# A change to a kernel

A Trainium2 kernel in Tile. Each change is traced through the code before it is run; then its result is given, and at the end why.

## The inputs

From the reference program:

~~~python
D_MODEL = 1024
BATCH = 1
SEQ = 1024
DEPTH = 1
D_FF = 2816
CONV_K = 4
CHUNK = 64
EPS = 1e-6
GDN_HEADS = 8
GDN_HEAD_DIM = 128
GDN_W = GDN_HEADS * GDN_HEAD_DIM
SSM_HEADS = 16
SSM_HEAD_DIM = 64
SSM_GROUPS = 2
SSM_STATE = 128
SSM_W = SSM_HEADS * SSM_HEAD_DIM
SSM_BC_W = 2 * SSM_GROUPS * SSM_STATE
MIX_W = GDN_W + SSM_W
IN_W = 4 * GDN_W + 2 * GDN_HEADS + 2 * SSM_W + SSM_BC_W + SSM_HEADS
DT_MIN = 0.001
DT_MAX = 0.1
A_MIN = 1.0
A_MAX = 16.0
kernel_name = "hybrid_gdn_mamba2_macaron"
_drawn_inputs = setup_inputs
def setup_inputs(seed: int = 0) -> dict:
    key = jax.random.key(seed)
    ks = jax.random.split(key, 23)
    f32 = jnp.float32
    def dense(k, shape, fan_in):
        return jax.random.normal(k, shape, f32) * (fan_in ** -0.5)
    def gain(k, shape):
        return 1.0 + 0.02 * jax.random.normal(k, shape, f32)
    def dt_bias(k, n):
        dt = jnp.exp(jax.random.uniform(k, (DEPTH, n), f32, math.log(DT_MIN), math.log(DT_MAX)))
        return dt + jnp.log(-jnp.expm1(-dt))
    def a_log(k, n):
        return jnp.log(jax.random.uniform(k, (DEPTH, n), f32, A_MIN, A_MAX))
    return {
        "x": jax.random.normal(ks[0], (BATCH, SEQ, D_MODEL), f32),
        "ffn1_norm": gain(ks[1], (DEPTH, D_MODEL)),
        "ffn1_w_gate": dense(ks[2], (DEPTH, D_MODEL, D_FF), D_MODEL),
        "ffn1_w_up": dense(ks[3], (DEPTH, D_MODEL, D_FF), D_MODEL),
        "ffn1_w_down": dense(ks[4], (DEPTH, D_FF, D_MODEL), D_FF),
        "mix_norm": gain(ks[5], (DEPTH, D_MODEL)),
        "w_in": dense(ks[6], (DEPTH, D_MODEL, IN_W), D_MODEL),
        "gdn_conv_w": dense(ks[7], (DEPTH, CONV_K, 3 * GDN_W), CONV_K),
        "gdn_a_log": a_log(ks[8], GDN_HEADS),
        "gdn_dt_bias": dt_bias(ks[9], GDN_HEADS),
        "gdn_norm_w": gain(ks[10], (DEPTH, GDN_HEAD_DIM)),
        "ssm_conv_w": dense(ks[11], (DEPTH, CONV_K, SSM_W + SSM_BC_W), CONV_K),
        "ssm_conv_b": 0.02 * jax.random.normal(ks[12], (DEPTH, SSM_W + SSM_BC_W), f32),
        "ssm_a_log": a_log(ks[13], SSM_HEADS),
        "ssm_dt_bias": dt_bias(ks[14], SSM_HEADS),
        "ssm_d": 1.0 + 0.1 * jax.random.normal(ks[15], (DEPTH, SSM_HEADS), f32),
        "ssm_norm_w": gain(ks[16], (DEPTH, SSM_W)),
        "w_out": dense(ks[17], (DEPTH, MIX_W, D_MODEL), MIX_W),
        "ffn2_norm": gain(ks[18], (DEPTH, D_MODEL)),
        "ffn2_w_gate": dense(ks[19], (DEPTH, D_MODEL, D_FF), D_MODEL),
        "ffn2_w_up": dense(ks[20], (DEPTH, D_MODEL, D_FF), D_MODEL),
        "ffn2_w_down": dense(ks[21], (DEPTH, D_FF, D_MODEL), D_FF),
        "final_norm": gain(ks[22], (D_MODEL,)),
    }
def setup_inputs(seed=0):
    import zlib
    import numpy as np
    out = dict(_drawn_inputs(seed))
    spreads = {}
    factors = {'ffn1_norm': 5.068,
     'mix_norm': 2.769,
     'gdn_norm_w': 53.665,
     'ssm_conv_b': 19.326,
     'ssm_norm_w': 119.6,
     'ffn2_norm': 28.744,
     'final_norm': 22.579,
     'ssm_d': 39.44}
    for name, (base, spread) in spreads.items():
        noise = np.random.default_rng([zlib.crc32(name.encode()), seed]).standard_normal(out[name].shape)
        drawn = base * np.exp(spread * noise) if base else spread * noise
        out[name] = jnp.asarray(drawn.astype(out[name].dtype))
    for name, factor in factors.items():
        out[name] = (out[name] * factor).astype(out[name].dtype)
    return out
~~~

## The kernel

This version passes the check below. Parts that the changes do not touch are left out, as marked.

~~~python
from contextlib import ExitStack
import numpy as np
import concourse.bacc as bacc
import concourse.bass as bass
import concourse.tile as tile
from concourse import bass_utils, mybir
from concourse._compat import with_exitstack
from concourse.masks import make_identity
F32 = mybir.dt.float32
F32R = mybir.dt.float32r
I32 = mybir.dt.int32
BF16 = mybir.dt.bfloat16
# ... lines 13 to 16 left out
DRAM = bass.MemoryType.DRAM
P = 128
L = 1024
D = 1024
NB = L // P
NK = D // P
D_FF = 2816
NF2 = D_FF // 256
EPS = 1e-6
GH = 8
SH = 16
NG = GH + SH
# ... lines 29 to 40 left out
    gdn_conv_w, gdn_a_log, gdn_dt_bias, gdn_norm_w,
    ssm_conv_w, ssm_conv_b, ssm_a_log, ssm_dt_bias, ssm_d, ssm_norm_w, w_out,
    ffn2_norm, ffn2_w_gate, ffn2_w_up, ffn2_w_down, final_norm, out,
):
    nc = tc.nc
    V, A, G, T = nc.vector, nc.scalar, nc.gpsimd, nc.tensor
    ps = ctx.enter_context(tc.tile_pool(name="ps", bufs=1, space=PSUM))
    dram = ctx.enter_context(tc.tile_pool(name="dram", bufs=1, space=DRAM))
    const = ctx.enter_context(tc.tile_pool(name="const", bufs=1))
    wp = ctx.enter_context(tc.tile_pool(name="wp", bufs=2))
    ha = ctx.enter_context(tc.tile_pool(name="ha", bufs=1, reuse_waits="tile"))
    PS_BUFS = {"pj": 3, "mx": 2, "sc": 2, "oo": 1}
    def psum(tag):
        return ps.tile([P, 512], F32, name="ps_" + tag, tag=tag, bufs=PS_BUFS[tag])
    x_v = x[0].rearrange("(b p) d -> p b d", p=P)
    out_v = out[0].rearrange("(b p) d -> p b d", p=P)
    x_scr = dram.tile([P, NB, D], F32, name="x_scr")
# ... lines 58 to 64 stand in the diff
    G.memset(triu, 1.0)
    G.affine_select(out=triu, in_=triu, compare_op=ALU.is_ge, fill=0.0, base=0,
                    pattern=[[1, P]], channel_multiplier=-1)
    ones = const.tile([P, P], F32, name="ones")
    G.memset(ones, 1.0)
    cols = const.tile([P, 96 + 48 + 12 + 9 + 24], F32, name="cols")
    cw_g = cols[:, 0:96].rearrange("p (t c) -> p t c", t=4)
    cw_s = cols[:, 96:144].rearrange("p (t c) -> p t c", t=4)
    cb_s = cols[:, 144:156]
    nw = cols[:, 156:165]
    nrm = [cols[:, 165 + 8 * i:173 + 8 * i] for i in range(3)]
    def load_cols(pool):
        st = pool.tile([96, P], F32, name="colst", tag="q")
        st2 = pool.tile([93, P], F32, name="colst2", tag="q")
        nc.sync.dma_start(out=st, in_=gdn_conv_w[0].rearrange("t (c p) -> (t c) p", p=P))
        nc.sync.dma_start(out=st2[0:48], in_=ssm_conv_w[0].rearrange("t (c p) -> (t c) p", p=P))
# ... lines 81 to 85 left out
        pc = psum("mx")
        T.transpose(pc[:, 0:96], st, ident[0:96, 0:96])
        T.transpose(pc[:, 96:189], st2, ident[0:93, 0:93])
        V.tensor_copy(cols, pc[:, 0:189])
    def rsqrt_into(pool, y, v, tag):
        n = v.shape[1]
        V.tensor_scalar(out=y.bitcast(I32), in0=v.bitcast(I32), scalar1=-0.5,
                        scalar2=1597463007.0, op0=ALU.mult, op1=ALU.add)
        t = pool.tile([P, n], F32, name="rs_t", tag=tag)
        for _ in range(3):
            V.scalar_tensor_tensor(out=t, in0=y, scalar=-0.5, in1=v, op0=ALU.mult, op1=ALU.mult)
            V.tensor_tensor(out=t, in0=t, in1=y, op=ALU.mult)
            V.scalar_tensor_tensor(out=y, in0=t, scalar=1.5, in1=y, op0=ALU.add, op1=ALU.mult)
    def mm3(o, wh, wl, mh, ml, first, last):
        T.matmul(o, lhsT=wh, rhs=mh, start=first, stop=False)
        T.matmul(o, lhsT=wh, rhs=ml, start=False, stop=False)
        T.matmul(o, lhsT=wl, rhs=mh, start=False, stop=last)
    def wsplit(pool, st, tag):
        sh = list(st.shape)
        hi = pool.tile(sh, F32R, name="whi" + tag, tag="whi" + tag)
        lo = pool.tile(sh, F32R, name="wlo" + tag, tag="wlo" + tag)
        for j in range(2):
            if sh[1] < NK:
                n = sh[1] // 2
                sl = (slice(None), slice(j * n, (j + 1) * n))
            else:
                sl = (slice(None), slice(None), slice(j * P, (j + 1) * P))
            A.copy(out=hi[sl], in_=st[sl])
            V.tensor_tensor(out=lo[sl], in0=st[sl], in1=hi[sl].bitcast(F32), op=ALU.subtract)
        return hi, lo
    def load_cols_w(w, c0, c1=None):
        st = wp.tile([P, NK, 256], F32, name="wst", tag="wst")
        wv = w.rearrange("(k p) c -> p k c", p=P)
        if c1 is None:
# ... lines 120 to 123 left out
        return wsplit(wp, st, "")
    def load_rows_w(pool, w, r0, tag):
        st = wp.tile([P, 2, D], F32, name="wst", tag="wst")
# ... lines 127 to 131 left out
    def rms_stats(pool, xt, b0, nb, junk):
        ss = pool.tile([P, nb], F32, name="ss")
        for i in range(nb):
            A.activation(out=junk, in_=xt[b0 + i], func=AF.Square, accum_out=ss[:, i:i + 1])
        v = pool.tile([P, nb], F32, name="ssv")
        V.tensor_scalar(out=v, in0=ss, scalar1=1.0 / D, scalar2=EPS, op0=ALU.mult, op1=ALU.add)
# ... lines 138 to 140 left out
    def normalise(half, pool, xt, tags=None, jtag=None):
        junk = (pool.tile([P, D], BF16, name="junk", tag="q") if jtag is None else
                ha.tile([P, D], BF16, name="junk", tag=jtag))
        r = rms_stats(pool, xt, half * 4, 4, junk)
        xns = []
        for i in range(4):
            xin = xt[half * 4 + i]
            if tags is None:
# ... lines 149 to 153 left out
            if i % 2 == 0:
                A.mul(out=xn, in_=xin, mul=r[:, i:i + 1])
            else:
                V.tensor_scalar(out=xn, in0=xin, scalar1=r[:, i:i + 1], scalar2=None, op0=ALU.mult)
            xns.append(xn)
        return xns
    def transposed(xns, k):
        pt = psum("sc")
# ... lines 162 to 166 left out
        return ([ha.tile([P, 2, L], F32R, name="hhi", tag=f"h{i}") for i in range(4)],
                [ha.tile([P, 2, L], F32R, name="hlo", tag=f"h{i + 4}") for i in range(4)])
    def hsl(h, k, s):
        return h[k // 2][:, k % 2, s]
    def norm_ht(half, xns, wcol, hhi, hlo):
        ts = slice(half * 512, (half + 1) * 512)
        for k in range(NK):
            pt = transposed(xns, k)
# ... lines 175 to 178 left out
        A.copy(out=hi, in_=src)
        V.tensor_tensor(out=lo, in0=src, in1=hi.bitcast(F32), op=ALU.subtract)
# ... lines 181 to 205 left out
            t = pool.tile([P, 512], F32, name="bs", tag="q")
# ... lines 207 to 222 left out
        raw = wp.tile([P, NK, 256], F32, name="wst", tag="wst")
        nc.sync.dma_start(out=raw, in_=w.rearrange("(k p) c -> p k c", p=P)[:, :, p * 256:(p + 1) * 256])
        return raw
    def a_ops(pool, *prods):
        hi = wp.tile([P, 4, 4, P], F32R, name="ah", tag="whi")
        lo = wp.tile([P, 4, 4, P], F32R, name="al", tag="wlo")
# ... lines 229 to 260 left out
        for st in ops:
# ... lines 262 to 323 left out
    def hid_load(pool, scr, g):
        th, tl = (("b0", "b1"), ("b2", "b3"))[g % 2]
        hh = hbp[0].tile([P, 2, L], F32R, name="hid_h", tag=th)
        hl = hbp[0].tile([P, 2, L], F32R, name="hid_l", tag=tl)
        for half in range(2):
            ts = slice(half * 512, (half + 1) * 512)
            for j in range(2):
                t = pool.tile([P, 512], F32, name="hd", tag="q")
# ... lines 332 to 334 left out
    def down_all(pool, xt, x_src, w_down, scr, start, before_last, last_tags, done):
        cnt = [0]
        def tile_(tags, b, dh, parts, new=False):
            bs, ds = slice(b * P, (b + 1) * P), slice(dh * 512, (dh + 1) * 512)
# ... lines 339 to 357 left out
                st = wp.tile([P, 2, D], F32, name="wst", tag="wst")
# ... lines 359 to 371 left out
                    tile_(("mx", "sc", "mx", "sc", "oo"), b, dh, [cur], g == 0)
        last = hid_load(pool, scr, NF2 - 1), load_rows_w(wp, w_down, (NF2 - 1) * 256, "")
# ... lines 374 to 380 left out
    for un in range(4):
        if un % 2 == 0:
            w_seq.append((COL_B + un // 2 * P, COL_C + un // 2 * P))
        w_seq.append((COL_XS + un * 256, None))
        w_seq.append((COL_SZ + un * 256, None))
    for h in range(GH):
        w_seq.append((COL_Q + h * P, COL_K + h * P))
        w_seq.append((COL_V + h * P, COL_GZ + h * P))
    w_ready = []
    def prefetch():
        if w_seq:
            w_ready.append(load_cols_w(win, *w_seq.pop(0)))
    def next_w():
        w = w_ready.pop(0)
        prefetch()
        return w
    gates_w = []
    def load_gates_w():
        gw = wp.tile([P, NK, 64], F32R, name="gw", tag="wst")
        gates_w.append(gw)
        st = wp.tile([P, NK, 32], F32, name="gst", tag="wst")
# ... lines 402 to 404 left out
        A.copy(out=gw[:, :, 0:32], in_=st)
        V.tensor_tensor(out=gw[:, :, 32:64], in0=st, in1=gw[:, :, 0:32].bitcast(F32), op=ALU.subtract)
    def ffn_pools(c):
        hbp[:] = [c.enter_context(tc.tile_pool(name="hb", bufs=1, reuse_waits="tile"))]
        return c.enter_context(tc.tile_pool(name="np", bufs=1, reuse_waits="tile"))
    class NormPool:
        def __init__(self, pool):
            self.pool = pool
        def tile(self, shape, dt, name, tag=None, bufs=None):
            tag = tag or name
            return self.pool.tile(shape, dt, name=name, tag=tag, bufs=bufs or (4 if tag == "q" else 2))
    def gate_up_phase(n, npool, H, w_gate, w_up, w_down, raws, ops):
        start = []
        def tail_hid():
            start.append([hid_load(npool, hid_scr[n], 0)])
        def tail_w():
            start[0].append(load_rows_w(wp, w_down, 0, ""))
        with tc.tile_pool(name=f"work{n}", bufs=1, side="right", reuse_waits="tile") as work:
            gate_up_all(npool, H, w_gate, w_up, hid_scr[n], raws, ops, work, [tail_hid, tail_w])
        return start
    with ExitStack() as c1:
        npool = NormPool(ffn_pools(c1))
        H = {}
        with tc.tile_pool(name="x1", bufs=1, side="right", reuse_waits="tile") as xp:
# ... lines 429 to 433 left out
            raws.append(a_load(ffn1_w_up[0], 0))
# ... lines 435 to 444 left out
        xp = c1.enter_context(tc.tile_pool(name="x1b", bufs=1, side="right", reuse_waits="tile"))
        xt = blocks(xp, "xtb")
        h2 = []
        def norm_mix(b):
            nc.sync.dma_start(out=x_scr[:, b], in_=xt[b])
            if b == 5:
                norm_ht(0, normalise(0, npool, xt), nrm[1], *h2)
            elif b == NB - 1:
                norm_ht(1, normalise(1, npool, xt, ("b0", "b1")), nrm[1], *h2)
        def before_last():
            load_gates_w()
            prefetch()
            h2.extend(new_ht())
        down_all(npool, xt, x_v, ffn1_w_down[0], hid_scr[0], start, before_last, ("mx", "mx", "oo"), norm_mix)
        hhi, hlo = h2
    cm = ExitStack()
    gp = cm.enter_context(tc.tile_pool(name="gates", bufs=1, reuse_waits="tile"))
    def proj_half(hi, lo, j, half):
        cs = slice(j * P, (j + 1) * P)
        ts = slice(half * 512, (half + 1) * 512)
        p = psum("pj")
# ... lines 466 to 481 stand in the diff
        for half in range(2):
            if between is not None:
                between(half)
            p = proj_half(*w, j, half)
            A.copy(out=pre[:, 3 + half * 512:3 + (half + 1) * 512], in_=p)
            A.mul(out=dst[:, half * 512:(half + 1) * 512], in_=p, mul=cw[:, 3, c:c + 1])
        for t in range(3):
            V.scalar_tensor_tensor(out=dst, in0=pre[:, t:t + L], scalar=cw[:, t, c:c + 1], in1=dst,
                                   op0=ALU.mult, op1=ALU.add)
        if bias is None:
            A.activation(out=dst, in_=dst, func=AF.Silu)
        else:
            A.activation(out=dst, in_=dst, func=AF.Silu, bias=bias)
    beta = gp.tile([P, NB, GH], F32, name="beta")
    dtn = gp.tile([P, NB, SH], F32, name="dtn")
    ngc = gp.tile([P, NB, NG], F32, name="ngc")
# ... lines 498 to 507 stand in the diff
    with tc.tile_pool(name="gtmp", bufs=1, side="right", reuse_waits="tile") as tp:
        bias = tp.tile([P, NG], F32, name="gbias")
        nc.sync.dma_start(out=bias[:, 0:GH], in_=gdn_dt_bias[0].partition_broadcast(P))
        nc.sync.dma_start(out=bias[:, GH:NG], in_=ssm_dt_bias[0].partition_broadcast(P))
        alog = tp.tile([P, NG], F32, name="alog")
        gw = gates_w[0]
        nc.sync.dma_start(out=alog[:, 0:GH], in_=gdn_a_log[0].partition_broadcast(P))
        nc.sync.dma_start(out=alog[:, GH:NG], in_=ssm_a_log[0].partition_broadcast(P))
        gsb = gp.tile([64, L], F32, name="gsb", tag="xst", bufs=2)
        def gate_proj(half):
            ts = slice(half * 512, (half + 1) * 512)
            p = psum("pj")
            for k in range(NK):
                T.matmul(p[0:64], lhsT=gw[:, k], rhs=hsl(hhi, k, ts), start=(k == 0), stop=False)
                T.matmul(p[0:64], lhsT=gw[:, k], rhs=hsl(hlo, k, ts), start=False, stop=(k == NK - 1))
            A.copy(out=gsb[:, ts], in_=p[0:64])
        wa = next_w()
        bt = gp.tile([P, L], F32, name="bt", tag="xst", bufs=2)
        conv_silu(s1, wa, 0, cw_s, 8, bt, bias=cb_s[:, 8:9], between=gate_proj)
        pt = psum("mx")
        for b in range(NB):
            T.transpose(pt[:, b * 64:(b + 1) * 64], gsb[:, b * P:(b + 1) * P], ident[0:64, 0:64])
        ptv = pt.rearrange("p (b c) -> p b c", c=64)
        glo = tp.tile([P, NB, 32], F32, name="glo", tag="q")
        A.copy(out=glo, in_=ptv[:, :, 32:64])
        gt = tp.tile([P, NB, 32], F32, name="gt")
        V.tensor_tensor(out=gt, in0=ptv[:, :, 0:32], in1=glo, op=ALU.add)
        e1 = tp.tile([P, NB, GH], F32, name="e1")
        A.activation(out=e1, in_=gt[:, :, 0:GH], func=AF.Exp, scale=-1.0)
        V.tensor_scalar(out=e1, in0=e1, scalar1=1.0, scalar2=None, op0=ALU.add)
        V.reciprocal(out=beta, in_=e1)
        av = tp.tile([P, NB, NG], F32, name="av")
        V.tensor_tensor(out=av, in0=gt[:, :, GH:32],
                        in1=bias.unsqueeze(1).to_broadcast([P, NB, NG]), op=ALU.add)
        sp = tp.tile([P, NB, NG], F32, name="sp")
        s = tp.tile([P, NB, NG], F32, name="s")
        s2 = tp.tile([P, NB, NG], F32, name="s2")
        q = tp.tile([P, NB, NG], F32, name="q")
        V.scalar_tensor_tensor(out=s, in0=av, scalar=-1.0, in1=av, op0=ALU.mult, op1=ALU.max)
        A.activation(out=s, in_=s, func=AF.Exp, scale=-1.0)
        V.tensor_scalar(out=s2, in0=s, scalar1=2.0, scalar2=None, op0=ALU.add)
        V.reciprocal(out=s2, in_=s2)
        V.tensor_tensor(out=s, in0=s, in1=s2, op=ALU.mult)
        V.tensor_tensor(out=s2, in0=s, in1=s, op=ALU.mult)
        V.tensor_scalar(out=q, in0=s2, scalar1=1.0 / 17.0, scalar2=None, op0=ALU.mult)
        for c in (15, 13, 11, 9, 7, 5, 3):
            V.scalar_tensor_tensor(out=q, in0=q, scalar=1.0 / c, in1=s2, op0=ALU.add, op1=ALU.mult)
        V.scalar_tensor_tensor(out=q, in0=q, scalar=1.0, in1=s, op0=ALU.add, op1=ALU.mult)
        V.tensor_scalar(out=sp, in0=av, scalar1=0.0, scalar2=None, op0=ALU.max)
        V.scalar_tensor_tensor(out=sp, in0=q, scalar=2.0, in1=sp, op0=ALU.mult, op1=ALU.add)
        V.tensor_copy(dtn, sp[:, :, GH:NG])
        A.activation(out=alog, in_=alog, func=AF.Exp)
        g = tp.tile([P, NB, NG], F32, name="g", tag="s")
        V.scalar_tensor_tensor(out=g, in0=sp, scalar=-1.0,
                               in1=alog.unsqueeze(1).to_broadcast([P, NB, NG]),
                               op0=ALU.mult, op1=ALU.mult)
        gf = g.rearrange("p b h -> p (b h)")
        pc = psum("mx")
        T.matmul(pc[:, 0:192], lhsT=triu, rhs=gf, start=True, stop=True)
        T.matmul(pc[:, 256:448], lhsT=ones, rhs=gf, start=True, stop=True)
        gc = tp.tile([P, NB, NG], F32, name="gc", tag="s2")
        gcf = gc.rearrange("p b h -> p (b h)")
        V.tensor_copy(gcf, pc[:, 0:192])
        V.tensor_scalar(out=ngc, in0=gc, scalar1=-1.0, scalar2=None, op0=ALU.mult)
        A.activation(out=egt.rearrange("p b h -> p (b h)"), in_=pc[:, 256:448], func=AF.Exp)
        V.tensor_tensor(out=wend.rearrange("p b h -> p (b h)"), in0=pc[:, 256:448], in1=gcf,
                        op=ALU.subtract)
# ... lines 575 to 581 stand in the diff
            pr = psum("mx")
            for i in range(4):
                T.transpose(pr[0:NG, i * P:(i + 1) * P], gc[:, half * 4 + i, :], ident)
            A.copy(out=grow[:, half * 512:(half + 1) * 512], in_=pr[0:NG])
        nc.sync.dma_start(out=g_scr, in_=grow)
# ... lines 587 to 593 stand in the diff
        if un % 2 == 0:
            if grp > 0:
                wa = next_w()
                bt = gp.tile([P, L], F32, name="bt", tag="xst", bufs=2)
                conv_silu(s1, wa, 0, cw_s, 8 + grp, bt, bias=cb_s[:, 8 + grp:9 + grp])
            ct = s1.tile([P, L], F32, name="ct")
            conv_silu(s1, wa, 1, cw_s, 10 + grp, ct, bias=cb_s[:, 10 + grp:11 + grp])
            bn = s1.tile([P, NB, P], F32, name="bn")
            cbt = s1.tile([P, NB, P], F32, name="cbt")
            for half in range(2):
                hb = slice(half * 4, (half + 1) * 4)
                pt = psum("mx")
                for i in range(4):
                    b = half * 4 + i
                    T.transpose(pt[:, i * P:(i + 1) * P], bt[:, b * P:(b + 1) * P], ident)
                A.copy(out=bn[:, hb], in_=pt.rearrange("p (i c) -> p i c", i=4))
                pt = psum("mx")
                for i in range(4):
                    bs = slice((half * 4 + i) * P, (half * 4 + i + 1) * P)
                    T.matmul(pt[:, i * P:(i + 1) * P], lhsT=bt[:, bs], rhs=ct[:, bs], start=True, stop=True)
                A.copy(out=cbt[:, hb], in_=pt.rearrange("p (i c) -> p i c", i=4))
# ... lines 615 to 630 stand in the diff
                for j in range(2):
# ... lines 632 to 652 stand in the diff
                for j in range(2):
                    A.activation(out=md[:, i, j], in_=md[:, i, j], func=AF.Exp,
                                 bias=ngc[:, b + j, hh:hh + 1])
# ... lines 656 to 688 stand in the diff
                    for i in range(4):
                        hh = GH + 4 * un + i
                        A.mul(out=sn[:, i * 64:(i + 1) * 64], in_=st[:, i * 64:(i + 1) * 64],
# ... lines 692 to 706 stand in the diff
    cs_.close()
    pools = []
# ... lines 709 to 747 stand in the diff
        out_bufs.append([ha.tile([P, 2, D], F32, name="xa", tag=f"h{i}") for i in range(4)])
        out_bufs.append([ha.tile([P, 2, L], F32R, name="mtt", tag=f"h{i + 4}") for i in range(4)])
        ready0.append(group_prep(0))
    with ExitStack() as cg:
        g1 = cg.enter_context(tc.tile_pool(name="gdn1", bufs=1, reuse_waits="tile"))
        g2 = cg.enter_context(tc.tile_pool(name="gdn2", bufs=2, reuse_waits="tile"))
        for h in range(GH):
            hl = h % 2
            qt = gp.tile([P, L], F32, name="qt", tag="xst", bufs=2)
            kt = g2.tile([P, L], F32, name="kt", bufs=3)
            vt_ = g1.tile([P, L], F32, name="vt_")
            wa = next_w()
            conv_silu(g1, wa, 0, cw_g, h, qt)
            conv_silu(g1, wa, 1, cw_g, 8 + h, kt)
            wa = next_w()
            conv_silu(g1, wa, 0, cw_g, 16 + h, vt_)
            zc = g1.tile([P, L], F32, name="zc")
            for half in range(2):
                A.activation(out=zc[:, half * 512:(half + 1) * 512], in_=proj_half(*wa, 1, half),
                             func=AF.Silu)
            nc.sync.dma_start(out=z_scr[h], in_=zc)
            if h == GH - 1:
                out_start()
            qe = g2.tile([P, L], F32, name="qe")
            dt = g2.tile([P, NB, P], F32, name="dt")
            nc.sync.dma_start(out=dt, in_=g_scr[h].rearrange("(b t) -> b t", b=NB).partition_broadcast(P))
            A.activation(out=qe, in_=dt.rearrange("p b t -> p (b t)"), func=AF.Exp)
            causal(dt, (NB,))
            for b in range(NB):
                A.activation(out=dt[:, b], in_=dt[:, b], func=AF.Exp, bias=ngc[:, b, h:h + 1])
# ... lines 778 to 781 left out
            for b0 in range(0, NB, 2):
                pg = psum("mx")
                b2 = slice(b0, b0 + 2)
                for i in range(2):
                    bs = slice((b0 + i) * P, (b0 + i + 1) * P)
                    T.matmul(pg[:, i * 256:i * 256 + P], lhsT=kt[:, bs], rhs=kt[:, bs], start=True, stop=True)
                    T.matmul(pg[:, i * 256 + P:(i + 1) * 256], lhsT=kt[:, bs], rhs=qt[:, bs],
                             start=True, stop=True)
                    jd = g1.tile([P, P], BF16, name="jd")
                    V.scalar_tensor_tensor(out=jd, in0=pg[:, i * 256:i * 256 + P], scalar=1.0, in1=ident,
                                           op0=ALU.mult, op1=ALU.mult,
                                           accum_out=tk[:, b0 + i:b0 + i + 1])
                V.tensor_scalar(out=tk[:, b2], in0=tk[:, b2], scalar1=EPS, scalar2=None, op0=ALU.add)
                V.reciprocal(out=br2[:, b2], in_=tk[:, b2])
                V.tensor_tensor(out=br2[:, b2], in0=br2[:, b2], in1=beta[:, b2, h], op=ALU.mult)
                for i in range(2):
                    V.scalar_tensor_tensor(out=u[:, b0 + i], in0=pg[:, i * 256:i * 256 + P],
                                           scalar=br2[:, b0 + i:b0 + i + 1], in1=dt[:, b0 + i],
# ... lines 800 to 803 left out
            fs_u = dram.tile([4, NB, 32, 32], F32, name="fs_u", bufs=2)
            for j in range(4):
                js = slice(32 * j, 32 * j + 32)
# ... lines 807 to 812 left out
            for half in range(2):
                pt = psum("mx")
                for i in range(4):
                    b = half * 4 + i
                    T.transpose(pt[:, i * P:(i + 1) * P], qt[:, b * P:(b + 1) * P], ident)
                for i in range(4):
                    b = half * 4 + i
                    jk = g2.tile([P, P], BF16, name="jk", bufs=1)
                    A.activation(out=jk, in_=pt[:, i * P:(i + 1) * P], func=AF.Square,
                                 accum_out=ssq[:, b:b + 1])
            cq = g2.tile([P, NB], F32, name="cq")
            V.tensor_scalar(out=cq, in0=ssq, scalar1=EPS * P, scalar2=EPS * EPS * P,
                            op0=ALU.mult, op1=ALU.add)
            for half in range(2):
                pt = psum("mx")
                for i in range(4):
                    b = half * 4 + i
                    T.transpose(pt[:, i * P:(i + 1) * P], vt_[:, b * P:(b + 1) * P], ident)
                hb = slice(half * 4, half * 4 + 4)
                V.tensor_tensor(out=vr[:, hb], in0=pt.rearrange("p (i c) -> p i c", i=4),
                                in1=rin[:, hb].unsqueeze(2).to_broadcast([P, 4, P]), op=ALU.mult)
            fs_x = dram.tile([4, NB, 32, 32], F32, name="fs_x", bufs=2)
# ... lines 835 to 869 left out
            for b in range(NB):
                ls = slice(b * 32, (b + 1) * 32)
                T.matmul(px[0:32, ls], lhsT=mt[32:64, b], rhs=xd[32:64, b], start=True, stop=True)
                T.matmul(px[64:96, ls], lhsT=mt[96:128, b], rhs=xd[96:128, b], start=True, stop=True)
                T.matmul(px[32:64, ls], lhsT=xd[32:64, b], rhs=mt[32:64, b], start=True, stop=True)
            pxv = px[:, 0:256].rearrange("p (b l) -> p b l", b=NB)
            G.memset(x64[0:32, :, 32:64], 0.0)
            A.copy(out=x64[0:32, :, 0:32], in_=xtr[0:32])
            A.copy(out=x64[32:64, :, 32:64], in_=xtr[32:64])
            A.mul(out=x64[32:64, :, 0:32], in_=pxv[32:64], mul=-1.0)
            V.tensor_scalar(out=u[0:32, :, 32:64], in0=pxv[0:32], scalar1=-1.0, scalar2=None, op0=ALU.mult)
            A.mul(out=u[64:96, :, 96:128], in_=pxv[64:96], mul=-1.0)
            pm = psum("sc")
            for b in range(NB):
                T.matmul(pm[64:128, b * 64:(b + 1) * 64], lhsT=u[0:64, b, 64:128], rhs=x64[:, b],
                         start=True, stop=True)
            A.copy(out=mt2[64:128], in_=pm[64:128].rearrange("p (b l) -> p b l", b=NB))
            px = psum("sc")
            for b in range(NB):
                T.matmul(px[0:64, b * 64:(b + 1) * 64], lhsT=mt2[64:128, b], rhs=u[64:128, b, 64:128],
# ... lines 890 to 893 left out
            for half in range(2):
                pt = psum("sc")
                for i in range(4):
                    b = half * 4 + i
                    T.transpose(pt[:, i * P:(i + 1) * P], kt[:, b * P:(b + 1) * P], ident)
                hb = slice(half * 4, half * 4 + 4)
                V.tensor_tensor(out=kd[:, hb], in0=pt.rearrange("p (i c) -> p i c", i=4),
                                in1=wend[:, hb, h:h + 1].to_broadcast([P, 4, P]), op=ALU.mult)
            st = None
            for b in range(NB):
                bs = slice(b * P, (b + 1) * P)
                rr = vr[:, b]
                if st is not None:
                    p1 = psum("sc")
                    T.matmul(p1[:, 0:P], lhsT=kt[:, bs], rhs=st, start=True, stop=True)
                    rr = g2.tile([P, P], F32, name="rr")
                    V.scalar_tensor_tensor(out=rr, in0=p1[:, 0:P], scalar=negeg[:, b, h:h + 1],
                                           in1=vr[:, b], op0=ALU.mult, op1=ALU.add)
                p2 = psum("sc")
                T.matmul(p2[:, 0:P], lhsT=u[:, b], rhs=rr, start=True, stop=True)
                vn = g2.tile([P, P], F32, name="vn")
                V.tensor_scalar(out=vn, in0=p2[:, 0:P], scalar1=br2[:, b:b + 1], scalar2=None, op0=ALU.mult)
                po = psum("oo")
                if st is not None:
                    T.matmul(po[:, 0:P], lhsT=qe[:, bs], rhs=st, start=True, stop=False)
                T.matmul(po[:, 0:P], lhsT=dt[:, b], rhs=vn, start=st is None, stop=True)
                if b < NB - 1:
                    p3 = psum("sc")
                    T.matmul(p3[:, 0:P], lhsT=kd[:, b], rhs=vn, start=True, stop=True)
                    sn = g2.tile([P, P], F32, name="sn")
                    if st is None:
                        V.tensor_copy(sn, p3[:, 0:P])
                    else:
                        V.scalar_tensor_tensor(out=sn, in0=st, scalar=egt[:, b, h:h + 1],
                                               in1=p3[:, 0:P], op0=ALU.mult, op1=ALU.add)
                    st = sn
                A.copy(out=vr[:, b], in_=po[:, 0:P])
            sso = g2.tile([P, NB], F32, name="sso")
            for b in range(NB):
                jk = g2.tile([P, P], BF16, name="jk2", bufs=1)
                A.activation(out=jk, in_=vr[:, b], func=AF.Square, accum_out=sso[:, b:b + 1])
            V.scalar_tensor_tensor(out=sso, in0=sso, scalar=1.0 / P, in1=cq, op0=ALU.mult, op1=ALU.add)
            co = g2.tile([P, NB], F32, name="co")
            rsqrt_into(g2, co, sso, "rsto")
            V.tensor_tensor(out=vr, in0=vr, in1=co.unsqueeze(2).to_broadcast([P, NB, P]), op=ALU.mult)
            nc.sync.dma_start(out=mix_scr[h // 2][:, :, hl * P:(hl + 1) * P], in_=vr)
# ... lines 940 to 942 left out
    xp2 = c2.enter_context(tc.tile_pool(name="x2", bufs=1, side="right", reuse_waits="tile"))
    xt2 = blocks(xp2, "xt2")
    pools.append(npool)
    xa, mtt = out_bufs
    def out_w(pr, dh):
        st = wp.tile([P, 4, 512], F32, name="wst", tag="wst")
        nc.sync.dma_start(out=st, in_=w_out[0][pr * 512:(pr + 1) * 512, dh * 512:(dh + 1) * 512]
                          .rearrange("(c p) d -> p c d", p=P))
        if pr == 0:
            return wsplit(wp, st, "")
        pool, th, tl = ((ha, "h4", "h5"), (hbp[0], "b4", "b5"))[dh]
        wh = pool.tile([P, 4, 512], F32R, name="whd", tag=th)
        wl = pool.tile([P, 4, 512], F32R, name="wld", tag=tl)
        for j in range(2):
            sl = slice(2 * j, 2 * j + 2)
            split(wh[:, sl], wl[:, sl], st[:, sl])
        return wh, wl
    def group_tile(n, b, dh, w, m):
        bs = slice(b * P, (b + 1) * P)
        ds = slice(dh * 512, (dh + 1) * 512)
# ... lines 963 to 973 stand in the diff
        else:
            m = [hbp[0].tile([P, 2, L], F32R, name="mt2", tag=f"b{2 * g + i}") for i in range(2)]
        out_prep(2 * n + g, *m)
        ms.append(m)
    def pair_tile(b, dh, w, ms, o):
        bs = slice(b * P, (b + 1) * P)
        ds = slice(dh * 512, (dh + 1) * 512)
        wh, wl = w
        p = psum("pj")
        for g in range(2):
            mh, ml = ms[g]
            for j in range(2):
                mm3(p, mh[:, j, bs], ml[:, j, bs], wh[:, 2 * g + j], wl[:, 2 * g + j],
                    g == 0 and j == 0, g == 1 and j == 1)
        V.tensor_tensor(out=o, in0=p, in1=o, op=ALU.add)
    ms = [], []
# ... lines 990 to 1004 left out
    for b in range(NB):
        pair_tile(b, 0, wa, ms[0], xa[b // 2][:, b % 2, 0:512])
# ... lines 1007 to 1009 left out
    for b in range(NB):
        V.tensor_tensor(out=xt2[b], in0=xt2[b], in1=xa[b // 2][:, b % 2], op=ALU.add)
# ... lines 1012 to 1029 left out
    xp2 = ctx.enter_context(tc.tile_pool(name="x2b", bufs=1, side="right", reuse_waits="tile"))
    xt2 = blocks(xp2, "xt2b")
    wrow = []
    def load_wrow():
        wrow.append(wp.tile([P, D], F32, name="wrow", tag="whi"))
        nc.sync.dma_start(out=wrow[0], in_=final_norm.partition_broadcast(P))
    def finish(b):
        ss = npool.tile([P, 2], F32, name="ss")
        for dh in range(2):
            junk = npool.tile([P, 512], BF16, name="junk", tag="q")
            A.activation(out=junk, in_=xt2[b][:, dh * 512:(dh + 1) * 512], func=AF.Square,
                         accum_out=ss[:, dh:dh + 1])
        v = npool.tile([P, 1], F32, name="ssv")
        V.tensor_tensor(out=v, in0=ss[:, 0:1], in1=ss[:, 1:2], op=ALU.add)
        V.tensor_scalar(out=v, in0=v, scalar1=1.0 / D, scalar2=EPS, op0=ALU.mult, op1=ALU.add)
        r = npool.tile([P, 1], F32, name="rstd")
        rsqrt_into(npool, r, v, "rst")
        for dh in range(2):
            ds = slice(dh * 512, (dh + 1) * 512)
            yo = npool.tile([P, 512], F32, name="yo", tag="q")
            V.scalar_tensor_tensor(out=yo, in0=xt2[b][:, ds], scalar=r[:, 0:1], in1=wrow[0][:, ds],
                                   op0=ALU.mult, op1=ALU.mult)
            nc.sync.dma_start(out=out_v[:, b, ds], in_=yo)
    down_all(npool, xt2, x_scr, ffn2_w_down[0], hid_scr[1], start, load_wrow,
             ("mx", "sc", "mx", "sc", "oo"), finish)
NAMES = ["x", "ffn1_norm", "ffn1_w_gate", "ffn1_w_up", "ffn1_w_down", "mix_norm", "w_in",
         "gdn_conv_w", "gdn_a_log", "gdn_dt_bias", "gdn_norm_w",
         "ssm_conv_w", "ssm_conv_b", "ssm_a_log", "ssm_dt_bias", "ssm_d", "ssm_norm_w", "w_out",
# ... lines 1058 to 1064 stand in the diff
        a = arrays[n]
        t = nc.dram_tensor(f"in_{n}_dram", a.shape, mybir.dt.from_np(a.dtype), kind="ExternalInput")
        aps[n] = t.ap()
        feed[f"in_{n}_dram"] = a
    o = nc.dram_tensor("out_0_dram", arrays["x"].shape, F32, kind="ExternalOutput")
    with tile.TileContext(nc) as tc:
        kernel_body(tc, *[aps[n] for n in NAMES], o.ap())
    r = bass_utils.run_bass_kernel_spmd(nc, [feed], core_ids=[0])
    return r.results[0]["out_0_dram"]
~~~

## The check

Each version is built for the chip and then run in the instruction-level simulator with its race detector on. The run must end, and the outputs must be finite and agree with the reference within bounds. A version can fail by a data race, a semaphore race, a deadlock, NaN or inf, wrong values, a read of memory that it has not written, or a refusal by the build. The simulator fills memory that was never written with NaN and refuses most reads of bytes that still belong to an earlier tile. Tile gives a tile its slot at its first write; tiles of one tag take their slots in the order in which the code first writes them, while other ready work may be reordered; a deadlock over slots is found when the kernel is built.

## Change 1, to the kernel above

~~~diff
--- before.py
+++ after.py
@@ -58,7 +58,8 @@
     z_scr = [dram.tile([P, L], F32, name=f"z_scr{i}") for i in range(GH)]
     hid_scr = [[dram.tile([P, 2, L], F32, name=f"hid_scr{n}_{i}") for i in range(NF2)] for n in range(2)]
     g_scr = dram.tile([NG, L], F32, name="g_scr")
-    mix_scr = [dram.tile([P, NB, 256], F32, name=f"mix_scr{i}") for i in range(8)]
+    mix_scr = [dram.tile([P, NB, 256], F32, name=f"mix_scr{i}") for i in range(4)]
+    ssm_scr = [dram.tile([P, 2, L], F32, name=f"ssm_scr{i}") for i in range(4)]
     ident = const.tile([P, P], F32, name="ident")
     make_identity(nc, ident)
     triu = const.tile([P, P], F32, name="triu")
@@ -466,16 +467,12 @@
         for k in range(NK):
             mm3(p, hi[:, k, cs], lo[:, k, cs], hsl(hhi, k, ts), hsl(hlo, k, ts), k == 0, k == NK - 1)
         return p
-    def proj_z(zt):
-        hi, lo = next_w()
-        for b0 in range(0, NB, 2):
-            p = psum("pj")
-            for i in range(2):
-                bs = slice((b0 + i) * P, (b0 + i + 1) * P)
-                o = p[:, i * 256:(i + 1) * 256]
-                for k in range(NK):
-                    mm3(o, hsl(hhi, k, bs), hsl(hlo, k, bs), hi[:, k, :], lo[:, k, :], k == 0, k == NK - 1)
-            A.activation(out=zt[:, b0:b0 + 2, :], in_=p.rearrange("p (i c) -> p i c", i=2), func=AF.Silu)
+    def proj_z(zts):
+        w = next_w()
+        for j in range(2):
+            for half in range(2):
+                A.activation(out=zts[j][:, half * 512:(half + 1) * 512], in_=proj_half(*w, j, half),
+                             func=AF.Silu)
     def conv_silu(pool, w, j, cw, c, dst, bias=None, between=None):
         pre = gp.tile([P, 1028], F32, name="pre")
         G.memset(pre[:, 0:3], 0.0)
@@ -498,10 +495,14 @@
     egt = gp.tile([P, NB, NG], F32, name="egt")
     wend = gp.tile([P, NB, NG], F32, name="wend")
     negeg = gp.tile([P, NB, GH], F32, name="negeg")
-    din = gp.tile([P, NB, SH], F32, name="din")
     dxe = gp.tile([P, NB, SH], F32, name="dxe")
     d_bc = gp.tile([P, SH], F32, name="d_bc")
     nc.sync.dma_start(out=d_bc, in_=ssm_d[0].partition_broadcast(P))
+    dcol = gp.tile([P, 8], F32, name="dcol")
+    d_v = d_bc.rearrange("p (c h) -> p c h", h=2)
+    for hh in range(2):
+        hp = slice(64 * hh, 64 * hh + 64)
+        V.tensor_copy(dcol[hp], d_v[hp, :, hh])
     cs_ = ExitStack()
     s1 = cs_.enter_context(tc.tile_pool(name="ssm1", bufs=1, reuse_waits="tile"))
     s2p = cs_.enter_context(tc.tile_pool(name="ssm2", bufs=2, reuse_waits="tile"))
@@ -575,7 +576,6 @@
         A.activation(out=wend, in_=wend, func=AF.Exp)
         A.activation(out=negeg, in_=gc[:, :, 0:GH], func=AF.Exp)
         V.tensor_scalar(out=negeg, in0=negeg, scalar1=-1.0, scalar2=None, op0=ALU.mult)
-        A.activation(out=din, in_=gc[:, :, GH:NG], func=AF.Exp)
         V.tensor_tensor(out=dxe, in0=dtn, in1=wend[:, :, GH:NG], op=ALU.mult)
         grow = s2p.tile([NG, L], F32, name="grow", tag="md", bufs=4)
         for half in range(2):
@@ -587,7 +587,6 @@
     def causal(t, reps):
         G.affine_select(out=t, in_=t, compare_op=ALU.is_ge, fill=NEG, base=0,
                         pattern=[[0, r] for r in reps] + [[1, P]], channel_multiplier=-1)
-    ssr = []
     rstd_g = []
     for un in range(4):
         grp = un // 2
@@ -615,16 +614,16 @@
         wa = next_w()
         xst = []
         for j in range(2):
-            xs_t = gp.tile([P, L], F32, name="xst", tag="xst", bufs=2)
+            xs_t = s1.tile([P, L], F32, name="xs", tag="xs", bufs=4)
             cc = un * 2 + j
             conv_silu(s1, wa, j, cw_s, cc, xs_t, bias=cb_s[:, cc:cc + 1])
             xst.append(xs_t)
         hs4 = slice(4 * un, 4 * un + 4)
         def bc2(t, b0):
             return t[:, b0:b0 + 2, hs4].unsqueeze(3).to_broadcast([P, 2, 4, 64])
-        zs = s2p.tile([P, NB, 256], F32, name="zs")
-        proj_z(zs)
-        xdts, xes, yds = [], [], []
+        zts = [s2p.tile([P, L], F32, name="zt", tag=f"zt{j}") for j in range(2)]
+        proj_z(zts)
+        xdts, xes = [], []
         for b0 in range(0, NB, 2):
             pt = psum("mx")
             for i in range(2):
@@ -632,21 +631,20 @@
                     T.transpose(pt[:, i * 256 + j * P:i * 256 + (j + 1) * P],
                                 xst[j][:, (b0 + i) * P:(b0 + i + 1) * P], ident)
             ptv = pt.rearrange("p (i h c) -> p i h c", i=2, h=4)
-            for name, lst, sc in (("xdt", xdts, bc2(dtn, b0)), ("xe", xes, bc2(dxe, b0)),
-                                  ("yd", yds, d_bc[:, hs4].unsqueeze(1).unsqueeze(3).to_broadcast([P, 2, 4, 64]))):
+            for name, lst, sc in (("xdt", xdts, bc2(dtn, b0)), ("xe", xes, bc2(dxe, b0))):
                 t = s1.tile([P, 2, 256], F32, name=name, tag=name, bufs=4)
                 V.tensor_tensor(out=t.rearrange("p i (h c) -> p i h c", h=4), in0=ptv, in1=sc, op=ALU.mult)
                 lst.append(t)
-        def bc(t, b):
-            return t[:, b, hs4].unsqueeze(2).to_broadcast([P, 4, 64])
-        def h4(t):
-            return t.rearrange("p (h c) -> p h c", h=4)
-        mds = []
+        mds, cts = [], []
         for b in range(0, NB, 2):
             md = s2p.tile([P, 4, 2, P], F32, name="md", bufs=4)
             bs2 = slice(b * P, (b + 2) * P)
             nc.sync.dma_start(out=md, in_=g_scr[GH + 4 * un:GH + 4 * un + 4, bs2]
                               .rearrange("h (c t) -> h c t", c=2).partition_broadcast(P))
+            cte = s2p.tile([P, 4, 2, P], F32, name="cte")
+            A.activation(out=cte, in_=md, func=AF.Exp)
+            V.tensor_tensor(out=cte, in0=cte, in1=ct[:, bs2].rearrange("p (c t) -> p c t", c=2)
+                            .unsqueeze(1).to_broadcast([P, 4, 2, P]), op=ALU.mult)
             causal(md, (4, 2))
             for i in range(4):
                 hh = GH + 4 * un + i
@@ -656,33 +654,19 @@
             V.tensor_tensor(out=md, in0=md,
                             in1=cbt[:, b:b + 2].unsqueeze(1).to_broadcast([P, 4, 2, P]), op=ALU.mult)
             mds.append(md)
+            cts.append(cte)
         st = None
-        ssu = s1.tile([P, NB], F32, name="ssu", tag="ssu", bufs=4)
-        for b in range(NB):
-            bs = slice(b * P, (b + 1) * P)
-            md = mds[b // 2]
-            xdt, xe, yb = xdts[b // 2][:, b % 2], xes[b // 2][:, b % 2], yds[b // 2][:, b % 2]
-            py = psum("sc")
-            def intra(i):
-                T.matmul(py[:, i * 64:(i + 1) * 64], lhsT=md[:, i, b % 2], rhs=xdt[:, i * 64:(i + 1) * 64],
-                         start=True, stop=True)
-            intra(0)
-            if st is not None:
-                po = psum("oo")
-                T.matmul(po[:, 0:256], lhsT=ct[:, bs], rhs=st, start=True, stop=True)
-            intra(1)
-            if b < NB - 1:
-                p3 = psum("sc")
-                T.matmul(p3[:, 0:256], lhsT=bn[:, b], rhs=xe, start=True, stop=True)
-            intra(2)
-            intra(3)
-            V.tensor_tensor(out=yb, in0=py[:, 0:256], in1=yb, op=ALU.add)
-            if st is not None:
-                yo = s2p.tile([P, 256], F32, name="yo", bufs=1)
-                V.tensor_tensor(out=h4(yo), in0=h4(po[:, 0:256]), in1=bc(din, b), op=ALU.mult)
-                V.tensor_tensor(out=yb, in0=yb, in1=yo, op=ALU.add)
-            if b < NB - 1:
-                sn = s2p.tile([P, 256], F32, name="sn2")
+        for b0 in range(0, NB, 2):
+            md, cte, xdt, xe = mds[b0 // 2], cts[b0 // 2], xdts[b0 // 2], xes[b0 // 2]
+            sts = []
+            for c in range(2):
+                b = b0 + c
+                sts.append(st)
+                if b == NB - 1:
+                    break
+                p3 = psum("oo")
+                T.matmul(p3[:, 0:256], lhsT=bn[:, b], rhs=xe[:, c], start=True, stop=True)
+                sn = s2p.tile([P, 256], F32, name="sn2", bufs=3)
                 if st is None:
                     V.tensor_copy(sn, p3[:, 0:256])
                 else:
@@ -692,15 +676,42 @@
                               mul=egt[:, b, hh:hh + 1])
                     V.tensor_tensor(out=sn, in0=p3[:, 0:256], in1=sn, op=ALU.add)
                 st = sn
-            V.tensor_tensor(out=zs[:, b], in0=zs[:, b], in1=yb, op=ALU.mult)
-            sq = s2p.tile([P, 256], BF16, name="sq2", bufs=1)
-            A.activation(out=sq, in_=zs[:, b], func=AF.Square, accum_out=ssu[:, b:b + 1])
-        nc.sync.dma_start(out=mix_scr[4 + un], in_=zs)
-        ssr.append(ssu)
+            py = psum("sc")
+            began = set()
+            def head_mm(i, c, w, rhs):
+                hp = slice(i % 2 * 64, i % 2 * 64 + 64)
+                T.matmul(py[hp, i // 2 * 256 + c * P:i // 2 * 256 + (c + 1) * P],
+                         lhsT=w[:, i * 64:(i + 1) * 64], rhs=rhs[:, i, c],
+                         start=i % 2 not in began, stop=False, skip_group_check=True)
+                began.add(i % 2)
+            for c in range(2):
+                for i in range(4):
+                    head_mm(i, c, xdt[:, c], md)
+            for c in range(2):
+                if sts[c] is not None:
+                    for i in range(4):
+                        head_mm(i, c, sts[c], cte)
+            for j in range(2):
+                xv = xst[j][:, b0 * P:(b0 + 2) * P]
+                V.scalar_tensor_tensor(out=xv, in0=xv, scalar=dcol[:, 2 * un + j:2 * un + j + 1],
+                                       in1=py[:, j * 256:(j + 1) * 256], op0=ALU.mult, op1=ALU.add)
+        for j in range(2):
+            V.tensor_tensor(out=zts[j], in0=xst[j], in1=zts[j], op=ALU.mult)
+            nc.sync.dma_start(out=ssm_scr[un][:, j], in_=zts[j])
+            if un % 2 == 0 and j == 0:
+                sq = s1.tile([P, L], F32, name="sq")
+                A.activation(out=sq, in_=zts[j], func=AF.Square)
+            else:
+                A.activation(out=xst[j], in_=zts[j], func=AF.Square)
+                V.tensor_tensor(out=sq, in0=sq, in1=xst[j], op=ALU.add)
         if un % 2 == 1:
+            pc = psum("mx")
+            for b in range(NB):
+                T.matmul(pc[:, 2 * b:2 * b + 2], lhsT=sq[:, b * P:(b + 1) * P], rhs=ones[:, 0:2],
+                         start=True, stop=True)
             sv = const.tile([P, NB], F32, name=f"sv{grp}")
-            V.tensor_tensor(out=sv, in0=ssr[-2], in1=ssr[-1], op=ALU.add)
-            V.tensor_scalar(out=sv, in0=sv, scalar1=1.0 / 512.0, scalar2=EPS, op0=ALU.mult, op1=ALU.add)
+            V.tensor_scalar(out=sv, in0=pc[:, 0:2 * NB].rearrange("p (b c) -> p b c", c=2)[:, :, 0],
+                            scalar1=1.0 / 512.0, scalar2=EPS, op0=ALU.mult, op1=ALU.add)
             rg = const.tile([P, NB], F32, name=f"rg{grp}")
             rsqrt_into(gp, rg, sv, "rst")
             rstd_g.append(rg)
@@ -709,39 +720,32 @@
     def out_prep(grp, mh, ml):
         nat = wp.tile([P, NB, 256], F32, name="nat", tag="wst")
         nc.sync.dma_start(out=nat, in_=mix_scr[grp])
-        if grp < 4:
-            zg = wp.tile([P, 2, L], F32, name="zg", tag="wst")
-            for j in range(2):
-                nc.sync.dma_start(out=zg[:, j], in_=z_scr[2 * grp + j])
-        else:
-            rg = rstd_g[(grp - 4) // 2]
-            for b in range(NB):
-                V.tensor_scalar(out=nat[:, b], in0=nat[:, b], scalar1=rg[:, b:b + 1], scalar2=None,
-                                op0=ALU.mult)
+        zg = wp.tile([P, 2, L], F32, name="zg", tag="wst")
         for j in range(2):
-            cc = 0 if grp < 4 else 1 + (grp - 4) * 2 + j
-            wcol = nw[:, cc:cc + 1]
+            nc.sync.dma_start(out=zg[:, j], in_=z_scr[2 * grp + j])
+        for j in range(2):
             for half in range(2):
                 pt = psum("mx")
                 for i in range(4):
                     T.transpose(pt[:, i * P:(i + 1) * P], nat[:, half * 4 + i, j * P:(j + 1) * P], ident)
                 ts = slice(half * 512, (half + 1) * 512)
-                if grp < 4:
-                    m = pools[0].tile([P, 512], F32, name="hd", tag="q")
-                    V.scalar_tensor_tensor(out=m, in0=pt, scalar=wcol, in1=zg[:, j, ts],
-                                           op0=ALU.mult, op1=ALU.mult)
-                    A.copy(out=mh[:, j, ts], in_=m)
-                    V.tensor_tensor(out=ml[:, j, ts], in0=m, in1=mh[:, j, ts].bitcast(F32),
-                                    op=ALU.subtract)
-                else:
-                    A.mul(out=mh[:, j, ts], in_=pt, mul=wcol)
-                    V.scalar_tensor_tensor(out=ml[:, j, ts], in0=pt, scalar=wcol,
-                                           in1=mh[:, j, ts].bitcast(F32),
-                                           op0=ALU.mult, op1=ALU.subtract)
+                m = pools[0].tile([P, 512], F32, name="hd", tag="q")
+                V.scalar_tensor_tensor(out=m, in0=pt, scalar=nw[:, 0:1], in1=zg[:, j, ts],
+                                       op0=ALU.mult, op1=ALU.mult)
+                A.copy(out=mh[:, j, ts], in_=m)
+                V.tensor_tensor(out=ml[:, j, ts], in0=m, in1=mh[:, j, ts].bitcast(F32), op=ALU.subtract)
+    def ssm_prep(n, mh, ml):
+        y = wp.tile([P, 2, L], F32, name="nat", tag="wst")
+        nc.sync.dma_start(out=y, in_=ssm_scr[n])
+        for j in range(2):
+            wcol = nw[:, 1 + 2 * n + j:2 + 2 * n + j]
+            A.mul(out=mh[:, j], in_=y[:, j], mul=wcol)
+            V.scalar_tensor_tensor(out=ml[:, j], in0=y[:, j], scalar=wcol, in1=mh[:, j].bitcast(F32),
+                                   op0=ALU.mult, op1=ALU.subtract)
     def group_prep(n):
         w = load_rows_w(wp, w_out[0], (4 + n) * 256, "")
         m = out_bufs[1][n % 2 * 2:n % 2 * 2 + 2]
-        out_prep(4 + n, *m)
+        ssm_prep(n, *m)
         return w, m
     out_bufs, ready0 = [], []
     def out_start():
@@ -963,11 +967,12 @@
         p = psum("pj")
         for j in range(2):
             mm3(p, m[0][:, j, bs], m[1][:, j, bs], w[0][:, j, ds], w[1][:, j, ds], j == 0, j == 1)
+        o = xa[b // 2][:, b % 2, ds]
+        r = rstd_g[n // 2][:, b:b + 1]
         if n == 0:
-            A.copy(out=xa[b // 2][:, b % 2, ds], in_=p)
+            A.mul(out=o, in_=p, mul=r)
         else:
-            o = xa[b // 2][:, b % 2, ds]
-            V.tensor_tensor(out=o, in0=p, in1=o, op=ALU.add)
+            V.scalar_tensor_tensor(out=o, in0=p, scalar=r, in1=o, op0=ALU.mult, op1=ALU.add)
     def pair_prep(n, g, ms):
         if n == 0:
             m = mtt[2 * g:2 * g + 2]
@@ -1058,7 +1063,7 @@
          "ffn2_norm", "ffn2_w_gate", "ffn2_w_up", "ffn2_w_down", "final_norm"]
 def kernel(**inputs):
     arrays = {n: np.ascontiguousarray(inputs[n]) for n in NAMES}
-    nc = bacc.Bacc("TRN2", target_bir_lowering=False, num_devices=1)
+    nc = bacc.Bacc("TRN2", target_bir_lowering=False, num_devices=1, dynamic_dma_scratch_size=1024)
     aps = {}
     feed = {}
     for n in NAMES:
~~~

### Trace

1. The diff, in order.
 - DRAM: `mix_scr` goes from 8 to 4 tiles; four `ssm_scr` of [P, 2, L] are new.
 - `proj_z`: now channel-major through `proj_half`, into two [P, L] tiles.
 - `gp`: `din` goes, `dcol` [P, 8] comes.
 - `s1`: `xs` (4 bufs) and `sq` come; `yd` and `ssu` go.
 - `s2p`: `zs` becomes `zt0`/`zt1`; `cte` comes with the pool's 2 bufs; `sn2` has 3; `yo` and `sq2` go.
 - Scan: pairs of blocks, `py` in "sc", `p3` in "oo", column halves of the array, one start per half.
 - Square sums: a matmul against `ones[:, 0:2]` into "mx".
 - `out_prep` loses its SSM half; `ssm_prep` is new; `rstd_g` is applied in `group_tile`.
 - `dynamic_dma_scratch_size=1024`.

2. Scratch indices. GDN writes `mix_scr[h // 2]` for h 0..7, so 0..3, and `out_prep(2 * n + g, *m)` reads that range. `ssm_scr[un][:, j]` is written for un 0..3 and j 0..1. `group_prep` calls `ssm_prep(n, ...)`. `nw[:, 1 + 2 * n + j]` equals the old `1 + (grp - 4) * 2 + j`. This closes.

3. `dcol`. `d_bc` is filled by DMA first. `d_v[hp, :, hh]` puts head 2c+hh on partitions 64hh..64hh+63 of column c, and both halves are written. Reader column `2 * un + j` holds heads 4un+2j and 4un+2j+1, which are the two 64-channel halves of `xst[j]`. All 128 partitions agree.

4. `cte` slots: do four live tiles deadlock in two slots? Blocks 0 and 2 take both. Block 4's `A.activation(out=cte, in_=md, ...)` needs the first slot back, and its last readers are the `head_mm` calls of pair b0=0. Those need md0, cte0, xdts[0], xes[0], "sc", "oo" and `sn2`, none of which waits for block 4's cte. The `md` tag has 4 slots, so md of block 4 is loadable meanwhile. Ready work may pass the waiting write, and the order of first writes within the tag is kept. Pair 0 frees slot 0 and pair 1 frees slot 1, so there is no cycle. The exp reads `md` before `causal(md, (4, 2))` overwrites it, as a tracked WAR.

5. State slots. Pair 0: sts = [None, s0], and s1 is written. Pair 1: sts = [s1, s2], with s2 and s3 written. The update to s3 needs s2 and a free slot, and s0 is freed by pair 0's matmuls. Last pair: b=6 appends s5 and writes s6; b=7 appends s6 and breaks. Three slots suffice.

6. PSUM bits in `py`. For i=0, c=0, start clears one bank on quadrants 0 and 1. For i=1, c=0 it clears quadrants 2 and 3. The other intra matmuls carry start=False on clear bits, so they overwrite. The state matmuls hit the same columns with bits set, so they add. The Trainium skill's PSUM page names this idiom: `first_mm` only on the first matmul in a bank × quadrant, later groups on disjoint columns. Could a start run late and clear bits? All intra matmuls of a pair have the same `md` and `xdt` producers and become ready together, and TensorE matmuls start and complete in program order. The state matmuls overlap intra columns and follow them. The missing stop has no hardware effect, and `skip_group_check=True` is given. K=128 throughout, so no two row tiles share the bank.

7. Arithmetic. Intra: xdt (s × channel) against md (s × t) gives channel × t. State: st (n × channel) against exp(g_t)·C (n × t) equals the old `din` scaling. `py` column j·256 + c·128 + t meets `xst[j][:, b0 * P + ...]`. The in-place update of `xv` follows the transposes that read `xst`. The operands are SBUF plus one PSUM tensor, which is legal on VectorE.

8. Square sums. `sq` is created at un even, j=0, and then takes three additions: 4×128 = 512 channels, matching 1.0 / 512.0. The `pc` matmuls are isolated starts; a clear touches bits, not data. `sv` reads the even columns 0..14, all written. `group_tile` multiplies by the token's `rstd` after the contraction, which commutes with it; n == 0 writes and later n add. The values agree.

9. Scratch parameter. A smaller SWDGE carveout frees SBUF. The printed DMAs use `nc.sync`; lines left out cannot be checked.

10. Space, in bytes per partition, while `gates`, `ssm1` and `ssm2` are open.
 - `wp`: wst, whi, wlo, 2 × 8192 each: 49152.
 - `ha`: h0..h7: 65536.
 - `const`: 3 × 512 + 768 + 4 × 32: 2432.
 - `gp`: 4128 + 256 + 512 + 3 × 768 + 256 + 512 + 64 + 32 + 8192 + 32 = 16288.
 - `ssm1`: ct, bn, cbt 12288; xs 16384; xdt 8192; xe 8192; sq 4096: 49152.
 - `ssm2`: zt 16384; md 16384; cte 8192; sn2 3072: 44032.
 - Sum 226592.
The SBUF page gives 224 KiB active, 229376; less 1024 of scratch leaves 228352. This sum alone leaves 1760.

11. Does another pool coexist? `with tc.tile_pool(name="gtmp", bufs=1, side="right", ...)` opens after `ssm1` and `ssm2` and closes while both are open. Its tags: bias 96, alog 96, q 1024, gt 1024, e1 256, and av, sp, s, s2 at 768 each: 5568. The sum becomes 232160, which is 3808 over 228352 and over the physical 229376 too.

12. Test of that sum on the version that passes: `gp` 16768, `ssm1` 36992, `ssm2` 36352, with 117120 for `wp`, `ha` and `const`, make 207232; with `gtmp` 212800. Its limit is about 229376 − 16384 = 212992, so about 192 bytes remain. The model fits. The sharing `tag="s"`, `tag="s2"`, `tag="q"` in `gtmp` is then exactly what a full `gtmp` beside full `ssm1` and `ssm2` requires. Growth is 19360 against 15360 released plus about 192 spare. The one escape is a builder that reserves a pool's tags only as they are first used: `xs`, `cte` and `sq` come after `gtmp` closes, and 226592 would fit. The printed lines do not settle that.

13. Weighing. Data flow, PSUM bits, slots and indices close; the riskiest new access there is the shared-bank accumulation in `head_mm`, closed by `start=i % 2 not in began`. The one open item is space: with pools reserved whole, the build has no room for `gtmp` beside the grown SSM pools, and it would refuse before anything runs. With lazy reservation the version fits and should pass. The forecast is a refusal for space, with real doubt.

Verdict before the run: the build refuses it (chance of passing: 45 in 100).

### Result

The version was refused by the build.

~~~text
ValueError: Not enough space for pool "gtmp" with 5.4375 kb per partition, max_allocated=0 in MemoryType.SB. There was 1.5625 kb per partition left
  Pool allocated at kernel.py:509
  line 1076, in kernel: kernel_body(tc, *[aps[n] for n in NAMES], o.ap())
~~~

## Trying a fix

Step 11 found it: `gtmp` needs 5568 bytes, the message's 5.4375 kb, beside the grown SSM pools, and only 1.5625 kb (1600) is left. A repair must release 3968; `sq` fits the `xs` slots, whose own tag costs 4096.

~~~diff
--- before.py
+++ after.py
@@ -700,5 +700,5 @@
             nc.sync.dma_start(out=ssm_scr[un][:, j], in_=zts[j])
             if un % 2 == 0 and j == 0:
-                sq = s1.tile([P, L], F32, name="sq")
+                sq = s1.tile([P, L], F32, name="sq", tag="xs", bufs=4)
                 A.activation(out=sq, in_=zts[j], func=AF.Square)
             else:
~~~

The room becomes 5696 bytes against 5568, so `gtmp` fits with 128 to spare. The new risk is slots: of every two units, five `xs` tiles share four slots, but when the odd unit's second `xs` tile is first written, the even unit's two are dead after finite work that needs neither. So no cycle arises. A fault hidden by the refusal, in `cte` slots or the shared `py` bank, remains possible. Chance of passing: 82 in 100.

The patched version passed the check.

The run confirms that moving `sq` into the `xs` slots makes room for `gtmp`, and that the later scan code passes; the patched version was not run on a chip. The patch cures the fault for the check. The 128 bytes to spare are arithmetic, not a printed figure. It gives up the separate slot: the odd unit's second `xs` tile now waits until an `xs` tile of the even unit is released.

## Why change 1 failed

A pool counts at its full size from its opening, so tags first written after a short-lived pool closes still take room from it. The refusal shows this: with room taken only at first writes, `gtmp` would have fitted. Before the change, the smaller SSM pools protected these lines, even beside the larger DMA scratch.

On a chip. The build refuses this version, so no program exists and nothing reaches a chip.

The trace in hindsight. The forecast was right. Steps 10 to 12 decided it, with 5568 for `gtmp` exact. Step 10's "leaves 1760" is false: the message gives 1.5625 kb, 1600 bytes. Step 11's 3808 is therefore not the shortage: 5568 − 1600 is 3968. The missing 160 bytes are not located. If they are also in the earlier version, step 12's "192 bytes remain" is 32 (not run). The result settles step 12's open doubt: pools are not reserved tag by tag. Steps 3 to 8 were not reached in this version's run; the patched version keeps the lines they treat, apart from the slots of `sq` and `xs`, and passed. Step 9 rested partly on left-out DMA lines.

To carry over. When a change adds tags or buffers to long-lived pools, add the full size of every pool open where a short-lived pool such as `gtmp` is placed, including tags first written only after it closes, and compare with the active SBUF less the DMA scratch and less the 160 bytes found missing here.
